# A change to a kernel

A Trainium2 kernel in raw Bass. Each change is traced through the code before it is run; then its result is given, and at the end why.

## The inputs

From the reference program:

~~~python
D_MODEL = 2048
BATCH = 1
SEQ = 256
DEPTH = 2
N_HEADS = 32
HEAD_DIM = 64
SWA_KV_HEADS = 4
SWA_WINDOW = 128
Q_BLOCK = 128
NSA_KV_HEADS = 4
CMP_LEN = 32
CMP_STRIDE = 16
CMP_HIDDEN = 512
SEL_LEN = 64
SEL_TOPK = 16
NSA_WINDOW = 512
D_FF = 5632
CONV_WIDTH = 3
RMS_EPS = 1e-6
MASK_VALUE = -1e30
FORCE_VALUE = 1e30
N_MIXERS = 2
N_SWA_LAYERS = (DEPTH + 1) // 2
N_NSA_LAYERS = DEPTH // 2
SWA_IN = N_HEADS * HEAD_DIM + 2 * SWA_KV_HEADS * HEAD_DIM
NSA_IN = N_HEADS * HEAD_DIM + 6 * NSA_KV_HEADS * HEAD_DIM + 3 * N_HEADS
F32 = jnp.float32
kernel_name = 'hybrid_swa_sink_nsa_convffn'
_drawn_inputs = setup_inputs
def setup_inputs(seed: int = 0) -> dict:
    key = jax.random.key(seed)
    ks = iter(jax.random.split(key, 32))
    def rnd(shape, scale):
        return jax.random.normal(next(ks), shape, jnp.float32) * scale
    HD = N_HEADS * HEAD_DIM
    return {
        'x': rnd((BATCH, SEQ, D_MODEL), 1.0),
        'norm_g': 1.0 + rnd((DEPTH, 4, D_MODEL), 0.02),
        'swa_w_in': rnd((N_SWA_LAYERS, D_MODEL, SWA_IN), D_MODEL ** -0.5),
        'swa_b_in': rnd((N_SWA_LAYERS, SWA_IN), 0.02),
        'swa_sinks': rnd((N_SWA_LAYERS, N_HEADS), 0.5),
        'swa_w_o': rnd((N_SWA_LAYERS, HD, D_MODEL), HD ** -0.5),
        'swa_b_o': rnd((N_SWA_LAYERS, D_MODEL), 0.02),
        'nsa_w_in': rnd((N_NSA_LAYERS, D_MODEL, NSA_IN), D_MODEL ** -0.5),
        'nsa_cmp_pe': rnd((N_NSA_LAYERS, 2, CMP_LEN, HEAD_DIM), 0.1),
        'nsa_cmp_w1': rnd((N_NSA_LAYERS, 2, CMP_LEN * HEAD_DIM, CMP_HIDDEN), (CMP_LEN * HEAD_DIM) ** -0.5),
        'nsa_cmp_b1': rnd((N_NSA_LAYERS, 2, CMP_HIDDEN), 0.02),
        'nsa_cmp_w2': rnd((N_NSA_LAYERS, 2, CMP_HIDDEN, HEAD_DIM), CMP_HIDDEN ** -0.5),
        'nsa_cmp_b2': rnd((N_NSA_LAYERS, 2, HEAD_DIM), 0.02),
        'nsa_w_o': rnd((N_NSA_LAYERS, HD, D_MODEL), HD ** -0.5),
        'ffn_w_gate': rnd((DEPTH, D_MODEL, D_FF), D_MODEL ** -0.5),
        'ffn_w_up': rnd((DEPTH, D_MODEL, D_FF), D_MODEL ** -0.5),
        'ffn_conv_w': rnd((DEPTH, CONV_WIDTH, D_FF), CONV_WIDTH ** -0.5),
        'ffn_conv_b': rnd((DEPTH, D_FF), 0.02),
        'ffn_w_down': rnd((DEPTH, D_FF, D_MODEL), D_FF ** -0.5),
    }
def setup_inputs(seed=0):
    import zlib
    import numpy as np
    out = dict(_drawn_inputs(seed))
    spreads = {}
    factors = {'nsa_cmp_b1': 6.862, 'nsa_cmp_b2': 4.131, 'ffn_conv_b': 3.557}
    for name, (base, spread) in spreads.items():
        noise = np.random.default_rng([zlib.crc32(name.encode()), seed]).standard_normal(out[name].shape)
        drawn = base * np.exp(spread * noise) if base else spread * noise
        out[name] = jnp.asarray(drawn.astype(out[name].dtype))
    for name, factor in factors.items():
        out[name] = (out[name] * factor).astype(out[name].dtype)
    return out
~~~

## The kernel

This version passes the check below. Parts that the changes do not touch are left out, as marked.

~~~python
from contextlib import ExitStack
import numpy as np
import concourse.bass as bass
from concourse import mybir
F32 = mybir.dt.float32
F32R = mybir.dt.float32r
ALU = mybir.AluOpType
ACT = mybir.ActivationFunctionType
P = 128
S = 256
D = 2048
F = 5632
# ... lines 13 to 15 left out
HPG = NH // GROUPS
KT = D // P
FT = F // P
UNIT = 512
UT = UNIT // P
NF = F // UNIT
CK = 2
CW = CK * UNIT
RING = 4
CH = KT // CK
CHF = FT // CK
# ... lines 27 to 31 left out
FAR = 1e30
NO_KEY = 1e20
CAUSAL = S // 2 * 3
TT = S // P
NP = 16
KV0, Q0, O0, FF0, DN0 = 0, 1, 5, 9, 31
KC1, KS1, KW1, WK1, WV1, Q1, O1, FF1, DN1 = 35, 36, 37, 38, 39, 40, 44, 48, 70
UNITS = 74
# ... lines 40 to 46 left out
LAG = 2
FIRST_SLOT = 3
COMPRESSED, COMPRESSED_TURNED = -1, -2
LAST_SLOT = 47
PAIR_ORDER = [(0, c) for c in range(5)] + [(1, 0), (0, 5)] + [(1, c) for c in range(1, 6)] + [(0, 6), (0, 7), (1, 6), (1, 7)]
PARTS = [(0, 0), (0, 1), (1, 0), (1, 1)]
HELD = 3
PAIR_ROWS = 2 * NP
STACK_ROWS = 3 * PAIR_ROWS
STACK_AFTER = {3: (0,), 5: (1,), 7: (2, 3)}
LAST_STACK_BEFORE = {3: (0,), 5: (1,), 7: (2,)}
# ... lines 58 to 63 stand in the diff
    return CH * u + (CHF - CH) * longer
CHUNKS = first_chunk(UNITS)
MIXED_AT = first_chunk(KS1)
def used_up(u, c=CH - 1):
    return MIXED_AT + MIXED.index((u, c)) + 1
# ... lines 69 to 75 stand in the diff
    without += [KS1, KW1, WK1, WV1]
    return UT * sum(v not in without for v in range(u))
# ... lines 78 to 85 left out
def pair_steps():
    per, slots = len(attention_pairs(0)), CH * UT
    last = (GROUPS - 1) * per
    final = 2 * (per + LAG + 1) - 1
    at = [[[] for _ in range(slots)] for _ in range(GROUPS - 1)] + [[[] for _ in range(LAST_SLOT + 1)]]
    for k in range(2 * (GROUPS * per + LAG + 1)):
        m, h = divmod(k, 2)
        if m < last:
            slot = FIRST_SLOT + k * slots // (2 * per)
        else:
            slot = (GROUPS - 1) * slots + FIRST_SLOT + (k - 2 * last) * (LAST_SLOT - FIRST_SLOT) // final
# ... lines 97 to 99 left out
def block_steps():
    unit = CH * UT
# ... lines 102 to 123 left out
def block_pairs(b):
    first = (2 * HPG // 2 + 1) * (b // 4) + 1 + 2 * (b % 4)
# ... lines 126 to 133 left out
def build_program(nc, x, gains, stream, b_in, b_o, sinks, conv, pe, b1, w2, b2k, b2v, w_gates, out):
    with ExitStack() as ctx:
        def sb(name, shape, dt=F32, c=ctx):
            return c.enter_context(nc.sbuf_tensor(name, [P] + shape if isinstance(shape, list) else shape, dt))
        def sem(name):
            return ctx.enter_context(nc.semaphore(name))
        sets = [ctx.enter_context(nc.psum_tensor(f"set{i}", [P, UT, 512], F32)) for i in range(2)]
# ... lines 141 to 143 left out
        norm_banks = [sets[0], sets[1], sets[0], sets[1], sets[1]]
        raw = sb("raw", [RING, CW])
        whi = sb("whi", [RING, CW], F32R)
        wlo = sb("wlo", [RING, CW], F32R)
        x_sb = sb("x_sb", [CH, TT, FC])
# ... lines 149 to 154 stand in the diff
            vc_g = sb("vc_g", [GROUPS, 2, HD], F32R, c)
# ... lines 156 to 180 left out
        spare = sb("spare", [1])
# ... lines 182 to 188 stand in the diff
        with ExitStack() as c:
            hid = sb("hid", [FT, 2 * S], F32R, c)
            gate_in = sb("gate_in", [UT, S + 2], F32, c)
            gate = sb("gate", [UT, S], F32, c)
            cw = sb("cw", [UT, 4], F32, c)
# ... lines 194 to 199 stand in the diff
            with ExitStack() as c2:
                xT = sb("xT", [KT, S], F32, c2)
            with ExitStack() as c2:
                os_ = sb("os", [KT, 2 * S], F32R, c2)
            with ExitStack() as c2:
# ... lines 205 to 259 left out
        raw_in = [sem(f"raw_in{i}") for i in range(RING)]
        hi_ready, lo_ready, chunk_used = sem("hi_ready"), sem("lo_ready"), sem("chunk_used")
        raw_first, hi_first, lo_first = sem("raw_first"), sem("hi_first"), sem("lo_first")
        h_hi_first, h_first = sem("h_hi_first"), sem("h_first")
        half_ready, evacuated = sem("half_ready"), sem("evacuated")
# ... lines 265 to 277 left out
        y_first, y_scaled = sem("y_first"), sem("y_scaled")
# ... lines 279 to 286 left out
        hid_f, hid_hi, hid_ready = sem("hid_f"), sem("hid_hi"), sem("hid_ready")
# ... lines 288 to 297 left out
        vc_rep_hi, turned_low = sem("vc_rep_hi"), sem("turned_low")
# ... lines 299 to 304 stand in the diff
        diag_part, last_x, out_turned, last_copied = sem("diag_part"), sem("last_x"), sem("out_turned"), sem("last_copied")
        def out_bank(t, b):
            return sets[1][:, b, :] if t == 0 else sets[0][:, b, :] if b < 2 else sets[1][:, b - 2, :]
        N_CONST = 9
        def items_before(layer, g=0):
# ... lines 310 to 363 left out
        def _(sp):
# ... lines 365 to 386 left out
            for dst, src in consts:
                sp.dma_start(dst, src).then_inc(const_in, 16)
            turns = stream.rearrange("(n s) p c -> n s p c", s=RING)
            def fetch_run(lo, hi):
                with sp.Fori(0, (hi - lo) // RING) as n:
                    for s in range(RING):
                        sp.wait_ge(lo_ready, n * RING + (lo - RING + s + 1))
                        sp.dma_start(raw[:, s, :], turns[n + lo // RING, s]).then_inc(raw_in[s], 16)
            def fetch_outputs(o):
                for n, (k, c) in enumerate(PAIR_ORDER):
# ... lines 397 to 412 stand in the diff
                else:
                    sp.wait_ge(out_ready, n + 1 - (n == 7))
                sp.dma_start(out[:, 4 * b:4 * b + 4, t * P:(t + 1) * P],
                             out_f[:, 4 * b:4 * b + 4, t * P:(t + 1) * P]).then_inc(out_done, 16)
            sp.wait_ge(out_done, 16 * len(OUT_PARTS))
        @block.gpsimd
        def _(pool):
# ... lines 420 to 433 left out
            def causal(t, window):
                step(nc.gpsimd.affine_select(out=t[:, 0:P], in_=t[:, 0:P], compare_op=ALU.is_ge, fill=FAR,
                                             base=0, pattern=[[-1, P]], channel_multiplier=1))
                last = nc.gpsimd.affine_select(out=t[:, P:], in_=t[:, P:], compare_op=ALU.is_ge, fill=FAR,
# ... lines 438 to 477 left out
            def mask_values():
                for part, at in ((0, slice(0, 2 * PAIR_ROWS)), (1, slice(2 * PAIR_ROWS, STACK_ROWS))):
                    for g in range(GROUPS):
# ... lines 481 to 486 left out
                        pool.wait_ge(v_staged, GROUPS * part + g + 1)
            def stack_pair(g, p):
# ... lines 489 to 491 left out
                own = slice(p * PAIR_ROWS, (p + 1) * PAIR_ROWS)
                for k, part in enumerate((0, 1, 0)):
# ... lines 494 to 499 stand in the diff
                    nc.gpsimd.memset(blocks[0][:, :, :, GROUPS * NC:HD].bitcast(F32), 0.0).then_inc(pads_ready, 1)
                    nc.gpsimd.memset(blocks[1][:, :, :, GROUPS * NC:HD].bitcast(F32), 0.0).then_inc(pads_ready, 1)
                else:
                    pool.wait_ge(chunk_used, 2)
                if layer == 1:
                    pool.wait_ge(chunk_used, MIXED_AT + BLOCK_SPLITS[-1] + 1)
# ... lines 506 to 573 left out
                pool.wait_ge(chunk_used, first_chunk(ff))
                nc.gpsimd.tensor_copy(cw[:].rearrange("p a b -> p (a b)"), conv_sb[:, layer, 0, :]).then_inc(cw_ready, 1)
                with pool.Fori(1, NF) as f:
# ... lines 577 to 582 stand in the diff
            def chunk(c, last_c, g, slot, u, rhs, width, kt0, at, tile_before=None, spread=0):
                w = width
                for j in range(CK):
                    first, final = c == 0 and j == 0, c == last_c and j == CK - 1
                    r = rhs(kt0 + j)
                    def high(t):
                        cols = slice(j * UNIT + t * P, j * UNIT + (t + 1) * P)
                        return mm(sets[set_of(u)][:, t, 0:2 * w], whi[:, slot, cols], r, start=first, stop=final)
                    def low(t):
                        cols = slice(j * UNIT + t * P, j * UNIT + (t + 1) * P)
# ... lines 593 to 606 left out
                    for t in range(UT + 1):
# ... lines 608 to 616 left out
                        if final:
                            if t < UT:
                                low(t)
                            if t > 0:
                                last = high(t - 1)
                        else:
                            if t < UT:
                                high(t)
                            if t > 0:
                                last = low(t - 1)
                last.then_inc(chunk_used, 1)
            def unit(u, source, lp=None, width=S, waits=None, tile_before=None, after_chunk=None, spread=0, done=0):
                n = CH
                v = before_in_set(u)
                more_g, more_e = (lp[0] * lp[1], lp[0] * lp[2]) if lp else (0, 0)
                at = None if v is None else more_e + (UT * v + 1)
                for c in range(done, n):
                    g0 = first_chunk(u) + c
                    if waits:
                        waits(c)
                    chunk(c, n - 1, more_g + g0, g0 % RING, u, lambda kt: source[:, kt, :], width, CK * c, at,
                          tile_before, spread)
# ... lines 639 to 645 stand in the diff
                    turns = [(j, t, i) for j in range(CK) for i in range(3) for t in range(TT)]
                for m, (j, t, i) in enumerate(turns):
                    kt = CK * c + j
                    cols = slice(j * UNIT, (j + 1) * UNIT)
                    if tile_before and m % 3 == 0:
                        tile_before(m // 3)
                    if kt == 0 and i == 0:
                        pe.wait_ge(evacuated, UT * (u if u == O1 else u - 1))
                    if m == 0:
                        pe.wait_ge(lo_ready, g + 1)
                    part = slice(S * (i == 2) + t * P, S * (i == 2) + (t + 1) * P)
                    w = wlo if i == 1 else whi
                    final = kt == CK * n - 1 and i == 2
                    ins = mm(sets[0][:, CK * (k % 2) + t, :], source[:, kt, part], w[:, g % RING, cols],
                             start=kt == 0 and i == 0, stop=final)
# ... lines 661 to 674 stand in the diff
                    yield c, slice(kt * P, (kt + 1) * P), slice(n * P, (n + 1) * P)
# ... lines 676 to 685 left out
            def between_last(t, c, j):
                if (t, c, j) == (1, -1, 0):
# ... lines 688 to 710 stand in the diff
            def output_pair(u, waits, before):
                for n, (k, c) in enumerate(PAIR_ORDER):
                    if (u, k, c) == (O1, 1, 0):
                        pe.wait_ge(scores_read, items_before(1, GROUPS - 1))
                    waits(c)
# ... lines 716 to 740 left out
            def between_norm(n):
                def between(t, c, j):
                    if (t, c, j) == (1, -1, 0):
                        turn_part(n, 0, 0)
                    if (t, c, j) == (1, -1, 1 if n == 1 else 0):
                        turn_part(n, 1, 0)
                return between
            def h_waits(n):
                def waits(c):
                    if n == 0 and c == 0:
                        return
                    if n == 0:
                        turn_x(0, c)
                    elif c + 1 < CH:
                        turn_x(n, c + 1)
                    pe.wait_ge(h_ready, rest_count(n, c))
# ... lines 757 to 1052 left out
            for layer in range(2):
# ... lines 1054 to 1079 left out
                for k in range(2, 4):
                    token_unit(o0 + k, k, os_, between=between_norm(n) if k == 3 else None)
                first_chunks(n, ff)
                unit(ff, hs, waits=h_waits(n), done=CK)
                spread_r(n)
                unit(ff + 1, hs, spread=n)
# ... lines 1086 to 1099 stand in the diff
                for n, (c, f, at) in enumerate(bank_tiles(b)):
                    mm(out_bank(1, b)[:, at], x_sb[:, c, 1, f], ident[:], start=n == 0, stop=False)
# ... lines 1102 to 1111 left out
        def _(act):
            A = nc.scalar.activation
            def split(g0, more=0, turn=0):
                slot = g0 % RING
                act.wait_ge(raw_in[slot], turn + 16 * (g0 // RING + 1))
                if g0 >= RING:
                    act.wait_ge(chunk_used, more + (g0 - RING + 1))
                A(whi[:, slot, :], raw[:, slot, :], ACT.Copy).then_inc(hi_ready, 1)
            def loop_terms(lp):
                return (lp[0] * lp[1], lp[0] * (lp[1] // RING * 16), lp[0] * lp[2]) if lp else (0, 0, 0)
            def unit_first_half(u, lp=None, bias_of=None, scale=1.0, width=S, by_tile=False):
# ... lines 1123 to 1125 left out
                if bias_of is None:
                    if scale == 1.0 and not by_tile:
                        A(half[:, st, :, 0:width], sets[st][:, :, 0:width], ACT.Copy).then_inc(half_ready, UT)
                    else:
                        for t in range(UT):
                            A(half[:, st, t, :], sets[st][:, t, 0:S], ACT.Copy, scale=scale).then_inc(half_ready, 1)
                else:
                    for t in range(UT):
                        A(half[:, st, t, :], sets[st][:, t, 0:S], ACT.Identity, bias=bias_of(t),
# ... lines 1135 to 1150 stand in the diff
                act.wait_ge(total_sq, k + 1)
                A(root[:], sq_total[:], ACT.Sqrt, bias=eps[:], scale=1.0 / D).then_inc(root_ready, 1)
# ... lines 1153 to 1222 left out
            def prenorm(n, gain, u):
# ... lines 1224 to 1231 left out
                for c in range(CK, CH):
# ... lines 1233 to 1235 left out
                    if 3 <= c <= 6:
# ... lines 1237 to 1243 stand in the diff
                        src = sets[0][:, CK * (k % 2) + t, :]
                        if biased:
                            act.wait_ge(evacuated, UT * u + CK * (t + 1))
                            src = y[:, CK * k:CK * (k + 1), t, :]
                        if k > 0:
                            act.wait_ge(y_squared, 8 * n + 2 * (k - 1) + t + 1)
                        else:
                            act.wait_ge(x_squared, 8 * n + 7 + t)
                        dst = unread[:, t, :].rearrange("p (a f) -> p a f", a=CK) if biased else unread[:, t, :]
                        A(dst, src, ACT.Square, accum_out=sq_y[:, t, k:k + 1]).then_inc(y_squared, 1)
                        if k == 3:
                            act.wait_ge(y_squared, 8 * n + 7 + t)
                            act.wait_ge(y_part_ready, n + 1)
                            A(root[:, t:t + 1], sq_y[:, t, 3:4], ACT.Sqrt, bias=y_part[:, t:t + 1],
                              scale=1.0 / D).then_inc(y_root, 1)
                return evac
# ... lines 1260 to 1354 left out
            for layer in range(2):
# ... lines 1356 to 1471 left out
                def ffn_pair(ff, lp, f, first=False):
# ... lines 1473 to 1478 left out
                    A(gate[:], gate[:], ACT.Silu).then_inc(gate_ready, 1)
# ... lines 1480 to 1483 left out
                    act.wait_ge(hid_f, f + (NF * layer + 1))
                    A(hid[:, bass.ds(f * UT, UT), 0:S], gate[:], ACT.Copy).then_inc(hid_hi, 1)
                ffn_pair(ff, None, 0, True)
                with act.Fori(0, NF - 1) as f:
                    ffn_pair(ff + 2, (f, 2 * CH, 2 * UT), f + 1)
# ... lines 1489 to 1496 stand in the diff
                  ACT.Copy).then_inc(out_ready, 1)
            for b in range(2):
                copy_out(0, b, b + 1)
            y_evac(DN1 + 3, 3, 3, (1,))()
# ... lines 1501 to 1505 left out
        def _(dve):
            V = nc.vector
            def split(g0, more=0):
                slot = g0 % RING
                dve.wait_ge(hi_ready, more + (g0 + 1))
                V.tensor_tensor(wlo[:, slot, :], raw[:, slot, :], whi[:, slot, :].bitcast(F32),
                                ALU.subtract).then_inc(lo_ready, 1)
            def loop_terms(lp):
# ... lines 1514 to 1529 stand in the diff
                for t in range(UT):
                    dve.wait_ge(half_ready, more_e + (halves_before(u) + t + 1))
                    b, h = sets[st][:, t, width:2 * width], half[:, st, t, 0:width]
                    if scale is None:
# ... lines 1534 to 1536 left out
                    ins.then_inc(evacuated, 1)
# ... lines 1538 to 1610 left out
            def after_q0_split(c):
# ... lines 1612 to 1624 left out
                if c == RING + 6:
                    dve.wait_ge(v_ready, 1)
                    V.tensor_tensor(v_nat[:, 0, 1, :], v_nat[:, 0, 1, :], v_nat[:, 0, 0, :], ALU.subtract).then_inc(v_parted, 1)
# ... lines 1628 to 1634 stand in the diff
                                ALU.add).then_inc(evacuated, CK)
            def scale_y(u, n, k, t):
                cols = slice(k * UNIT, (k + 1) * UNIT)
# ... lines 1638 to 1644 stand in the diff
                                ALU.mult).then_inc(evacuated, CK)
            def y_evac(u, n, k):
                def evac():
                    if k == 3:
                        return
                    if k == 0:
# ... lines 1651 to 1657 stand in the diff
                        scale_y(u, n, k, t)
                    if k == 2:
                        part_of_y(n)
                return evac
            def add_y(lo, hi, done, by, tiles=(0, 1)):
                for t in tiles:
                    ins = V.scalar_tensor_tensor(x_sb[:, lo:hi, t, :], y[:, lo:hi, t, :], r_token[:, t:t + 1],
                                                 x_sb[:, lo:hi, t, :], ALU.mult, ALU.add)
                if done is not None:
                    ins.then_inc(done, by)
            def last_norm(n, u_last):
# ... lines 1669 to 1679 stand in the diff
                V.tensor_scalar(diag[:, 1, :], ident[:], r_token[:, 1:2], None, ALU.mult).then_inc(diag_part, 1)
# ... lines 1681 to 1696 stand in the diff
                for c in range(CK):
                    add_y(c, c + 1, x_part, 1, (0,))
                scale_y(u_last, n, 3, 0)
# ... lines 1700 to 1715 left out
                if n != 2:
                    scale_y(u_last, n, 3, 1)
                for c, kt in PARTS[2:]:
# ... lines 1719 to 1725 stand in the diff
                low_of_h(n + 1, gain, 2)
# ... lines 1727 to 1901 left out
            for layer in range(2):
# ... lines 1903 to 1993 left out
                def ffn_pair(ff, lp, f, first=False):
# ... lines 1995 to 2026 left out
                    dve.wait_ge(evacuated, more_e + UT * (ff + 2))
                    V.tensor_tensor(up[:, :, 2:], up[:, :, 2:], row_of_r(UT), ALU.mult).then_inc(ffn_scaled, 1)
                    dve.wait_ge(ffn_scaled, scaled + 2)
                    dve.wait_ge(gate_ready, f + (NF * layer + 1))
                    V.tensor_tensor(gate[:], gate[:], up[:, :, 2:], ALU.mult).then_inc(hid_f, 1)
                    dve.wait_ge(hid_hi, f + (NF * layer + 1))
                    V.tensor_tensor(hid[:, bass.ds(f * UT, UT), S:2 * S], gate[:],
                                    hid[:, bass.ds(f * UT, UT), 0:S].bitcast(F32), ALU.subtract).then_inc(hid_ready, 1)
# ... lines 2035 to 2042 stand in the diff
                    last_norm(n + 1, dn + 3)
def kernel(**a):
# ... lines 2045 to 2055 left out
    for layer in range(2):
# ... lines 2057 to 2063 left out
    stream = np.concatenate([p.reshape(-1, P, CW) for p in parts])
# ... lines 2065 to 2091 left out
~~~

## The check

Each version is built for the chip and then run in the instruction-level simulator with its race detector on. The run must end, and the outputs must be finite and agree with the reference within bounds. A version can fail by a data race, a semaphore race, a deadlock, NaN or inf, wrong values, a read of memory that it has not written, or a refusal by the build. The simulator fills memory that was never written with NaN and refuses most reads of bytes that still belong to an earlier tile. The race detector takes semaphore waits and drains, with what follows from them, as order. Queue order serves between TensorE's matmuls and transposes, except in the row-tile case below; on another engine it does not order a compute instruction's write after an earlier compute instruction's read, whatever the distance. It also counts as data races, when nothing orders them, two engines on one PSUM bank and 32-partition quadrant, reads included; two matmuls from different row tiles of one tiling mode into one bank and quadrant; and two Pool instructions in which different Q7 cores both read or both write the same 16 partitions, the cores being counted from each operand's start partition. A wait on an engine's compute instruction covers its earlier compute instructions. Most reads of SBUF or PSUM bytes last written under another tensor's name are refused, padding included.

## Change 1, to the kernel above

~~~diff
--- before.py
+++ after.py
@@ -58,6 +58,18 @@
 LAST_STACK_AFTER = {7: (3,)}
 BLOCK_SPLITS = (8, 10, 12, 14)
 FIRST_PRODUCTS = 10
+FOLDED = range(4, 21, 2)
+PLAIN = [c for c in range(CHF) if c not in FOLDED]
+DOWN_START, DOWN_END = 4, 5
+DOWN_ORDER = [(0, c) for c in PLAIN[:DOWN_START]]
+for q, c in enumerate(FOLDED):
+    DOWN_ORDER += [(0, c), (1, c), (0, PLAIN[DOWN_START + q])]
+    if q < len(FOLDED) - 1:
+        DOWN_ORDER += [(1, PLAIN[q])]
+DOWN_ORDER += [(1, c) for c in PLAIN[-DOWN_END:]]
+FOLDS = len(FOLDED)
+FIRST_FOLD = DOWN_ORDER.index((0, FOLDED[0]))
+DOWN_FIRST_DONE = max(i for i, (k, c) in enumerate(DOWN_ORDER) if k == 0) + 1
 OUT_PARTS = [(0, 0), (0, 1), (0, 2), (0, 3), (1, 0), (1, 1), (1, 2), (1, 3)]
 def first_chunk(u):
     longer = min(max(u - DN0, 0), 4) + min(max(u - DN1, 0), 4)
@@ -69,7 +81,18 @@
 def freed_by(u, c=CH - 1):
     return MIXED.index((u, c)) + RING
 def end_of(u):
-    return first_chunk(u) + 14 if u in (O0, O1) else first_chunk(u + 1)
+    if u in (O0, O1):
+        return first_chunk(u) + 14
+    if u in (DN0, DN0 + 2, DN1, DN1 + 2):
+        return first_chunk(u) + DOWN_FIRST_DONE
+    return first_chunk(u + 1)
+def is_down(u):
+    return DN0 <= u < DN0 + 4 or u >= DN1
+def fold_at(i):
+    n, part = divmod(i - FIRST_FOLD, RING)
+    return n if 0 <= n < FOLDS and part < CK else None
+def folds_before(u):
+    return FOLDS * {DN0: 0, DN0 + 2: 1, DN1: 2, DN1 + 2: 3}[u]
 def halves_before(u):
     without = [b for base in (O0, DN0, O1, DN1) for b in range(base, base + 4)]
     without += [b for base in (Q0, Q1) for b in range(base, base + GROUPS)]
@@ -149,6 +172,10 @@
         with ExitStack() as c:
             half = sb("half", [2, UT, S], F32, c)
         with ExitStack() as c:
+            fold_w = sb("fold_w", [4, UNIT], F32, c)
+        with ExitStack() as c:
+            fold_w_lo = sb("fold_w_lo", [4, UNIT], F32R, c)
+        with ExitStack() as c:
             turned = sb("turned", [2, 2, CAUSAL], F32, c)
             with ExitStack() as c2:
                 bo_last = sb("bo_last", [UNIT], F32, c2)
@@ -182,7 +209,12 @@
         with ExitStack() as c:
             hs = sb("hs", [KT, 2 * S], F32R, c)
         with ExitStack() as c:
-            bo_rows = sb("bo_rows", [D], F32, c)
+            with ExitStack() as c2:
+                bo_rows = sb("bo_rows", [D], F32, c2)
+            with ExitStack() as c2:
+                fold_w_hi = sb("fold_w_hi", [3, UNIT], F32R, c2)
+                hid_sum = sb("hid_sum", [CK, S], F32, c2)
+            sb("hold_bo", [D], F32, c)
             gain_rows = sb("gain_rows", [D], F32, c)
             y = sb("y", [CH, TT, FC], F32, c)
         sb("hold_h", [KT * 2 * S], F32R)
@@ -194,6 +226,11 @@
         with ExitStack() as c:
             sb("under_squares", [FT, 2 * S], F32, c)
             unread = sb("unread", [TT, UNIT], F32, c)
+            fold_h_hi = sb("fold_h_hi", [4, P], F32R, c)
+            with ExitStack() as c2:
+                fold_h = sb("fold_h", [4, P], F32, c2)
+            with ExitStack() as c2:
+                fold_h_lo = sb("fold_h_lo", [4, P], F32R, c2)
         with ExitStack() as c:
             out_f = sb("out_f", [KT, S], F32, c)
         with ExitStack() as c:
@@ -299,6 +336,9 @@
         v_parted, rows_merged, turned_masked = sem("v_parted"), sem("rows_merged"), sem("turned_masked")
         cmp_made, vc_rep_ready, v_staged, cmp_step = sem("cmp_made"), sem("vc_rep_ready"), sem("v_staged"), sem("cmp_step")
         stacked = sem("stacked")
+        fold_w_made, fold_w_high, fold_w_low = sem("fold_w_made"), sem("fold_w_high"), sem("fold_w_low")
+        fold_h_step, fold_h_made, fold_h_high, fold_h_low = sem("fold_h_step"), sem("fold_h_made"), sem("fold_h_high"), sem("fold_h_low")
+        fold_used, shares_summed = sem("fold_used"), sem("shares_summed")
         summed, ffn_scaled = sem("summed"), sem("ffn_scaled")
         passed_dve, passed_pool = sem("passed_dve"), sem("passed_pool")
         out_ready, out_done = sem("out_ready"), sem("out_done")
@@ -397,16 +437,30 @@
                     g = first_chunk(o) + n
                     sp.wait_ge(lo_ready, g - RING + 1)
                     sp.dma_start(raw[:, g % RING, :], stream[first_chunk(o + k) + c]).then_inc(raw_in[g % RING], 16)
+            def fetch_down(u):
+                for i, (k, c) in enumerate(DOWN_ORDER):
+                    g = first_chunk(u) + i
+                    before = fold_at(i - RING)
+                    if before is None:
+                        sp.wait_ge(lo_ready, g - RING + 1)
+                    else:
+                        sp.wait_ge(fold_w_made, 4 * (folds_before(u) + before + 1))
+                        sp.wait_ge(lo_ready, first_chunk(u) + FIRST_FOLD + RING * before + CK)
+                    sp.dma_start(raw[:, g % RING, :], stream[first_chunk(u + k) + c]).then_inc(raw_in[g % RING], 16)
             fetch_run(2 * RING, first_chunk(O0))
             fetch_outputs(O0)
-            fetch_run(first_chunk(O0 + 2), MIXED_AT)
+            fetch_run(first_chunk(O0 + 2), first_chunk(DN0))
+            fetch_down(DN0)
+            fetch_down(DN0 + 2)
             for n, (u, c) in enumerate(MIXED):
                 g = MIXED_AT + n
                 sp.wait_ge(lo_ready, g - RING + 1)
                 sp.dma_start(raw[:, g % RING, :], stream[first_chunk(u) + c]).then_inc(raw_in[g % RING], 16)
             fetch_run(MIXED_AT + len(MIXED), first_chunk(O1))
             fetch_outputs(O1)
-            fetch_run(first_chunk(O1 + 2), CHUNKS)
+            fetch_run(first_chunk(O1 + 2), first_chunk(DN1))
+            fetch_down(DN1)
+            fetch_down(DN1 + 2)
             for n, (t, b) in enumerate(OUT_PARTS):
                 if (t, b) == (1, 2):
                     sp.wait_ge(last_copied, 1)
@@ -494,6 +548,41 @@
                     nc.gpsimd.tensor_copy(stack_c[k * PAIR_ROWS:(k + 1) * PAIR_ROWS, p, :],
                                           turned_c[own, part, :]).then_inc(stacked, 1)
                     pool.wait_ge(stacked, 3 * (UT * g + p) + k + 1)
+            def fold_operands(u, n):
+                q = folds_before(u) + n
+                turns = (first_chunk(u) + FIRST_FOLD + RING * n) // RING + 1
+                kt = CK * FOLDED[n]
+                h11, h21 = hid_sum[:, 0, 0:P], hid_sum[:, 0, P:S]
+                h12, h22 = hid_sum[:, 1, 0:P], hid_sum[:, 1, P:S]
+                w11, w21 = raw[:, 0, 0:UNIT], raw[:, 0, UNIT:CW]
+                w12, w22 = raw[:, 1, 0:UNIT], raw[:, 1, UNIT:CW]
+                nc.gpsimd.tensor_tensor(hid_sum[:], hid[:, kt:kt + CK, 0:S].bitcast(F32),
+                                        hid[:, kt:kt + CK, S:2 * S].bitcast(F32), ALU.add).then_inc(fold_h_step, 1)
+                pool.wait_ge(raw_in[0], 16 * turns)
+                pool.wait_ge(raw_in[1], 16 * turns)
+                if q > 0:
+                    pool.wait_ge(fold_used, 5 * (q - 1) + 2)
+                nc.gpsimd.tensor_tensor(fold_w[:, 0], w22, w12, ALU.subtract).then_inc(fold_w_made, 1)
+                if q > 0:
+                    pool.wait_ge(fold_used, 5 * (q - 1) + 4)
+                pool.wait_ge(fold_h_step, 3 * q + 1)
+                nc.gpsimd.tensor_tensor(fold_h[:, 0], h21, h22, ALU.add).then_inc(fold_h_step, 1)
+                nc.gpsimd.tensor_tensor(fold_h[:, 2], h11, h21, ALU.subtract)
+                pool.wait_ge(fold_h_step, 3 * q + 2)
+                nc.gpsimd.tensor_tensor(fold_h[:, 1], fold_h[:, 0], h11, ALU.subtract).then_inc(fold_h_step, 1)
+                pool.wait_ge(fold_h_step, 3 * q + 3)
+                nc.gpsimd.tensor_tensor(fold_h[:, 3], h12, fold_h[:, 1], ALU.subtract).then_inc(fold_h_made, 1)
+                if q > 0:
+                    pool.wait_ge(fold_w_low, 4 * (q - 1) + 2)
+                nc.gpsimd.tensor_tensor(fold_w[:, 1], w12, w11, ALU.subtract).then_inc(fold_w_made, 1)
+                pool.wait_ge(fold_w_made, 4 * q + 2)
+                if q > 0:
+                    pool.wait_ge(fold_used, 5 * (q - 1) + 4)
+                nc.gpsimd.tensor_tensor(fold_w[:, 2], w22, fold_w[:, 1], ALU.subtract).then_inc(fold_w_made, 1)
+                pool.wait_ge(fold_w_made, 4 * q + 3)
+                if q > 0:
+                    pool.wait_ge(fold_used, 5 * (q - 1) + 5)
+                nc.gpsimd.tensor_tensor(fold_w[:, 3], w21, fold_w[:, 2], ALU.subtract).then_inc(fold_w_made, 1)
             for layer in range(2):
                 if layer == 1:
                     pool.wait_ge(chunk_used, first_chunk(KC1))
@@ -577,6 +666,13 @@
                     pool.wait_ge(conv_step, f * 3 + layer * 3 * NF)
                     nc.gpsimd.tensor_copy(cw[:].rearrange("p a b -> p (a b)"),
                                           conv_sb[:, layer, f, :]).then_inc(cw_ready, 1)
+                dn = DN0 if layer == 0 else DN1
+                pool.wait_ge(chunk_used, first_chunk(dn))
+                pool.wait_ge(evacuated, UT * dn)
+                pool.wait_ge(hid_ready, NF * (layer + 1))
+                for u in (dn, dn + 2):
+                    for n in range(FOLDS):
+                        fold_operands(u, n)
         @block.tensor
         def _(pe):
             mm = nc.tensor.matmul
@@ -639,7 +735,7 @@
                     if after_chunk:
                         after_chunk(c)
             def token_chunk(u, k, source, c, g, tile_before=None):
-                n = CHF if source is hid else CH
+                n = CH
                 if c == n - 1:
                     turns = [(j, t, i) for t in range(TT) for j in range(CK) for i in range(3)]
                 else:
@@ -661,14 +757,80 @@
                     if final and t == 0:
                         ins.then_inc(y_first, 1)
                 ins.then_inc(chunk_used, 1)
-            def token_unit(u, k, source, waits=None, between=None):
-                n = CHF if source is hid else CH
-                for c in range(n - HELD if between else n):
-                    if waits:
-                        waits(c)
+            def token_unit(u, k, source, between=None):
+                for c in range(CH - HELD if between else CH):
                     token_chunk(u, k, source, c, first_chunk(u) + c)
                 if between:
-                    last_chunks(u, k, source, n, between)
+                    last_chunks(u, k, source, [(first_chunk(u) + c, c) for c in range(CH - HELD, CH)], between)
+            def plain_down(u, k, c, g, first, last):
+                if last:
+                    turns = [(j, t, i) for t in range(TT) for j in range(CK) for i in range(3)]
+                else:
+                    turns = [(j, t, i) for j in range(CK) for i in range(3) for t in range(TT)]
+                if first:
+                    pe.wait_ge(evacuated, UT * (u - 1))
+                pe.wait_ge(lo_ready, g + 1)
+                for j, t, i in turns:
+                    cols = slice(j * UNIT, (j + 1) * UNIT)
+                    part = slice(S * (i == 2) + t * P, S * (i == 2) + (t + 1) * P)
+                    w = wlo if i == 1 else whi
+                    final = last and j == CK - 1 and i == 2
+                    starts = first and j == 0 and i == 0 and (k, t) != (1, 0)
+                    ins = mm(sets[0][:, CK * k + t, :], hid[:, CK * c + j, part], w[:, g % RING, cols], start=starts, stop=final)
+                    if final and t == 0:
+                        ins.then_inc(y_first, 1)
+                ins.then_inc(chunk_used, 1)
+            def folded_down(u, n, g):
+                q = folds_before(u) + n
+                kt = CK * FOLDED[n]
+                first, final = n == 0, n == FOLDS - 1
+                def product(bank, h_hi, h_lo, w_hi, w_lo, start, stop):
+                    mm(bank, h_hi, w_hi, start=start, stop=False)
+                    mm(bank, h_hi, w_lo, start=False, stop=False)
+                    return mm(bank, h_lo, w_hi, start=False, stop=stop)
+                def share(b, i, w_hi, w_lo):
+                    return product(sets[1][:, b, :], fold_h_hi[:, i], fold_h_lo[:, i], w_hi, w_lo, first, final)
+                def tile(j, t):
+                    return hid[:, kt + j, t * P:(t + 1) * P], hid[:, kt + j, S + t * P:S + (t + 1) * P]
+                upper, lower = slice(0, UNIT), slice(UNIT, CW)
+                if first:
+                    pe.wait_ge(evacuated, UT * u)
+                    if u in (DN0 + 2, DN1 + 2):
+                        pe.wait_ge(shares_summed, 5 * (q // FOLDS))
+                pe.wait_ge(lo_ready, g + CK)
+                pe.wait_ge(fold_h_low, q + 1)
+                product(sets[0][:, 2, :], fold_h_hi[:, 3], fold_h_lo[:, 3], whi[:, 1, lower], wlo[:, 1, lower],
+                        first, False).then_inc(fold_used, 1)
+                pe.wait_ge(fold_w_low, 4 * q + 1)
+                share(3, 2, fold_w_hi[:, 0], fold_w_lo[:, 0]).then_inc(fold_used, 1)
+                pe.wait_ge(fold_w_low, 4 * q + 2)
+                share(2, 0, whi[:, 1, upper], wlo[:, 1, upper]).then_inc(fold_used, 1)
+                pe.wait_ge(fold_w_low, 4 * q + 3)
+                share(1, 1, fold_w_hi[:, 1], fold_w_lo[:, 2]).then_inc(fold_used, 1)
+                pe.wait_ge(fold_w_low, 4 * q + 4)
+                product(sets[0][:, 1, :], *tile(1, 1), fold_w_hi[:, 2], fold_w_lo[:, 3], False, False).then_inc(fold_used, 1)
+                product(sets[1][:, 0, :], *tile(0, 0), whi[:, 0, upper], wlo[:, 0, upper], first, final)
+                product(sets[0][:, 0, :], *tile(1, 0), whi[:, 0, lower], wlo[:, 0, lower], False, False).then_inc(chunk_used, CK)
+            def down_pair(u, layer, between=None):
+                held = len(DOWN_ORDER) - HELD
+                for i, (k, c) in enumerate(DOWN_ORDER):
+                    g = first_chunk(u) + i
+                    if between and i >= held:
+                        break
+                    if u in (DN0, DN1):
+                        if i == 0:
+                            pe.wait_ge(hid_ready, NF * layer + NF - 2)
+                        elif c // 2 >= NF - 2:
+                            pe.wait_ge(hid_ready, NF * layer + c // 2 + 1)
+                    n = fold_at(i)
+                    if n is None:
+                        last = i + 1 in (DOWN_FIRST_DONE, len(DOWN_ORDER))
+                        plain_down(u + k, k, c, g, (k, c) in ((0, 0), (1, 0)), last)
+                    elif k == 0:
+                        folded_down(u, n, g)
+                if between:
+                    last_chunks(u + 1, 1, hid, [(first_chunk(u) + i, DOWN_ORDER[i][1]) for i in range(held, len(DOWN_ORDER))],
+                                between)
             def bank_tiles(b):
                 for n in range(2 * CK):
                     c, kt = 2 * b + n // CK, n % CK
@@ -688,23 +850,23 @@
                     last_bank(0, 0)
                 if (t, c, j) == (1, -1, 1):
                     last_bank(0, 1)
-            def last_chunks(u, k, source, n, between):
+            def last_chunks(u, k, source, held, between):
                 for t in range(TT):
-                    for c in range(n - HELD, n):
-                        g = first_chunk(u) + c
+                    for m, (g, c) in enumerate(held):
+                        last = m == len(held) - 1
                         if t == 0:
                             pe.wait_ge(lo_ready, g + 1)
                         for j in range(CK):
-                            between(t, c - n, j)
+                            between(t, m - len(held), j)
                             kt = CK * c + j
                             cols = slice(j * UNIT, (j + 1) * UNIT)
                             for i in range(3):
                                 part = slice(S * (i == 2) + t * P, S * (i == 2) + (t + 1) * P)
                                 w = wlo if i == 1 else whi
-                                final = kt == CK * n - 1 and i == 2
+                                final = last and j == CK - 1 and i == 2
                                 ins = mm(sets[0][:, CK * (k % 2) + t, :], source[:, kt, part], w[:, g % RING, cols],
                                          start=False, stop=final)
-                        if t == 0 and c == n - 1:
+                        if t == 0 and last:
                             ins.then_inc(y_first, 1)
                         if t == 1:
                             ins.then_inc(chunk_used, 1)
@@ -1086,14 +1248,8 @@
                 with pe.Fori(0, NF - 1) as f:
                     for u in (ff + 2, ff + 3):
                         unit(u, hs, lp=(f, 2 * CH, 2 * UT))
-                def hid_waits(c):
-                    if c % 2 == 0 and c // 2 >= NF - 2:
-                        pe.wait_ge(hid_ready, NF * layer + c // 2 + 1)
-                    elif c == 0:
-                        pe.wait_ge(hid_ready, NF * layer + NF - 2)
-                for k in range(4):
-                    token_unit(dn + k, k, hid, hid_waits if k == 0 else None,
-                               None if k < 3 else between_last if layer else between_norm(n + 1))
+                down_pair(dn, layer)
+                down_pair(dn + 2, layer, between_last if layer else between_norm(n + 1))
             last_bank(0, 2)
             last_bank(0, 3)
             for b in range(SUMMED_BANKS):
@@ -1135,16 +1291,46 @@
                           scale=scale).then_inc(half_ready, 1)
             def unit(u, evac, lp=None, done=RING, after_split=None, norm_next=False):
                 more, turn, _ = loop_terms(lp)
-                n = CHF if (DN0 <= u < DN0 + 4 or u >= DN1) else CH
+                n = CH
                 g0 = first_chunk(u)
-                last = u == UNITS - 1
-                for c in range(done, n + (0 if last else 1 if norm_next else RING - 1)):
+                for c in range(done, n + (1 if norm_next else RING - 1)):
                     split(g0 + c, more, turn)
                     if after_split:
                         after_split(c)
                 evac()
                 if not norm_next:
                     split(g0 + n + RING - 1, more, turn)
+            def fold_w_split(q, i):
+                act.wait_ge(fold_w_made, 4 * q + i + 1)
+                A(whi[:, 1, 0:UNIT] if i == 1 else fold_w_hi[:, (0, None, 1, 2)[i]], fold_w[:, i], ACT.Copy).then_inc(fold_w_high, 1)
+            def fold_split(u, n):
+                q = folds_before(u) + n
+                g = first_chunk(u) + FIRST_FOLD + RING * n
+                fold_w_split(q, 0)
+                act.wait_ge(fold_h_made, q + 1)
+                A(fold_h_hi[:], fold_h[:], ACT.Copy).then_inc(fold_h_high, 1)
+                for slot in range(CK):
+                    act.wait_ge(raw_in[slot], 16 * (g // RING + 1))
+                act.wait_ge(chunk_used, g - RING + CK)
+                A(whi[:, 1, UNIT:CW], raw[:, 1, UNIT:CW], ACT.Copy)
+                A(whi[:, 0, :], raw[:, 0, :], ACT.Copy).then_inc(hi_ready, CK)
+                fold_w_split(q, 1)
+                fold_w_split(q, 2)
+                split(g + CK)
+                fold_w_split(q, 3)
+                split(g + CK + 1)
+            def down_pair(u, evacs, norm_next=False):
+                g0, n = first_chunk(u), len(DOWN_ORDER)
+                for f in range(FOLDS):
+                    fold_split(u, f)
+                for i in range(FIRST_FOLD + RING * FOLDS, DOWN_FIRST_DONE + RING - 1):
+                    split(g0 + i)
+                evacs[0]()
+                for i in range(DOWN_FIRST_DONE + RING - 1, n if u == DN1 + 2 else n + 1 if norm_next else n + RING - 1):
+                    split(g0 + i)
+                evacs[1]()
+                if not norm_next:
+                    split(g0 + n + RING - 1)
             def load_sqrt():
                 A(spare[:], eps[:], ACT.Sqrt)
             def take_root(k):
@@ -1237,7 +1423,7 @@
                         square_x(n, c - 3)
                 take_root(n)
             def y_evac(u, n, k, tiles=(0, 1)):
-                biased = O0 <= u < O0 + 4
+                biased = O0 <= u < O0 + 4 or is_down(u)
                 def evac():
                     for t in tiles:
                         act.wait_ge(y_first if t == 0 else chunk_used, 4 * n + k + 1 if t == 0 else end_of(u))
@@ -1489,8 +1675,9 @@
                 act.wait_ge(chunk_used, first_chunk(dn))
                 act.dma_start(gain_rows[:], rows[n + 1].partition_broadcast(P)).then_inc(rows_in, 16)
                 load_sqrt()
-                for k in range(4):
-                    unit(dn + k, y_evac(dn + k, n + 1, k, (0,) if k == 3 else (0, 1)), norm_next=k == 3)
+                for k in (0, 2):
+                    down_pair(dn + k, [y_evac(dn + k, n + 1, k), y_evac(dn + k + 1, n + 1, k + 1, (0,) if k == 2 else (0, 1))],
+                              norm_next=k == 2)
             def copy_out(t, b, turned):
                 act.wait_ge(out_turned, turned)
                 A(out_f[:, 4 * b:4 * b + 4, t * P:(t + 1) * P], out_bank(t, b).rearrange("p (a s) -> p a s", s=P),
@@ -1514,16 +1701,65 @@
                 return (lp[0] * lp[1], lp[0] * lp[2]) if lp else (0, 0)
             def unit(u, evac, lp=None, done=RING, after_split=None, norm_next=False):
                 more, _ = loop_terms(lp)
-                n = CHF if (DN0 <= u < DN0 + 4 or u >= DN1) else CH
+                n = CH
                 g0 = first_chunk(u)
-                last = u == UNITS - 1
-                for c in range(done, n + (0 if last else 1 if norm_next else RING - 1)):
+                for c in range(done, n + (1 if norm_next else RING - 1)):
                     split(g0 + c, more)
                     if after_split:
                         after_split(c)
                 evac()
                 if not norm_next:
                     split(g0 + n + RING - 1, more)
+            def fold_w_split(q, i):
+                dve.wait_ge(fold_w_high, 4 * q + i + 1)
+                if i == 2:
+                    dve.wait_ge(fold_w_made, 4 * (q + 1))
+                high = whi[:, 1, 0:UNIT] if i == 1 else fold_w_hi[:, (0, None, 1, 2)[i]]
+                V.tensor_tensor(wlo[:, 1, 0:UNIT] if i == 1 else fold_w_lo[:, i], fold_w[:, i], high.bitcast(F32),
+                                ALU.subtract).then_inc(fold_w_low, 1)
+            def fold_split(u, n):
+                q = folds_before(u) + n
+                g = first_chunk(u) + FIRST_FOLD + RING * n
+                fold_w_split(q, 0)
+                dve.wait_ge(fold_h_high, q + 1)
+                V.tensor_tensor(fold_h_lo[:], fold_h[:], fold_h_hi[:].bitcast(F32), ALU.subtract).then_inc(fold_h_low, 1)
+                dve.wait_ge(hi_ready, g + CK)
+                V.tensor_tensor(wlo[:, 1, UNIT:CW], raw[:, 1, UNIT:CW], whi[:, 1, UNIT:CW].bitcast(F32), ALU.subtract)
+                V.tensor_tensor(wlo[:, 0, :], raw[:, 0, :], whi[:, 0, :].bitcast(F32), ALU.subtract).then_inc(lo_ready, CK)
+                fold_w_split(q, 1)
+                split(g + CK)
+                fold_w_split(q, 2)
+                fold_w_split(q, 3)
+                split(g + CK + 1)
+            def sum_shares(u):
+                k = 0 if u in (DN0, DN1) else 2
+                done = 5 * (folds_before(u) // FOLDS)
+                def part(k, t):
+                    return y[:, CK * k:CK * (k + 1), t, :]
+                def share(b):
+                    return sets[1][:, b, :].rearrange("p (a f) -> p a f", a=CK)
+                dve.wait_ge(chunk_used, first_chunk(u) + FIRST_FOLD + RING * (FOLDS - 1) + CK)
+                V.tensor_copy(part(k, 0), share(0)).then_inc(shares_summed, 1)
+                dve.wait_ge(shares_summed, done + 1)
+                V.tensor_tensor(part(k + 1, 0), share(1), part(k, 0), ALU.add).then_inc(shares_summed, 1)
+                dve.wait_ge(shares_summed, done + 2)
+                V.tensor_tensor(part(k, 1), share(3), part(k + 1, 0), ALU.add).then_inc(shares_summed, 1)
+                dve.wait_ge(shares_summed, done + 3)
+                V.tensor_tensor(part(k + 1, 1), share(2), part(k, 1), ALU.add).then_inc(shares_summed, 1)
+                V.tensor_tensor(part(k + 1, 0), share(2), part(k + 1, 0), ALU.add).then_inc(shares_summed, 1)
+            def down_pair(u, evacs, norm_next=False):
+                g0, n = first_chunk(u), len(DOWN_ORDER)
+                for f in range(FOLDS):
+                    fold_split(u, f)
+                for i in range(FIRST_FOLD + RING * FOLDS, DOWN_FIRST_DONE + RING - 1):
+                    split(g0 + i)
+                sum_shares(u)
+                evacs[0]()
+                for i in range(DOWN_FIRST_DONE + RING - 1, n if u == DN1 + 2 else n + 1 if norm_next else n + RING - 1):
+                    split(g0 + i)
+                evacs[1]()
+                if not norm_next:
+                    split(g0 + n + RING - 1)
             def add_halves(u, dst, lp=None, scale=None, width=S):
                 _, more_e = loop_terms(lp)
                 st = set_of(u)
@@ -1628,7 +1864,11 @@
             def row_of_r(tiles):
                 return rnorm[:].unsqueeze(1).to_broadcast([P, tiles, S])
             def bias_y(u, n, k, t):
-                bias_row = (bo_last[:] if k == 3 else bo_rows[:, k * UNIT:(k + 1) * UNIT]).rearrange("p (a f) -> p a f", a=CK)
+                if is_down(u):
+                    dve.wait_ge(shares_summed, 5 * (2 * (u >= DN1) + k // 2 + 1))
+                    bias_row = y[:, CK * k:CK * (k + 1), t, :]
+                else:
+                    bias_row = (bo_last[:] if k == 3 else bo_rows[:, k * UNIT:(k + 1) * UNIT]).rearrange("p (a f) -> p a f", a=CK)
                 dve.wait_ge(y_first if t == 0 else chunk_used, 4 * n + k + 1 if t == 0 else end_of(u))
                 V.tensor_tensor(y[:, CK * k:CK * (k + 1), t, :],
                                 sets[0][:, CK * (k % 2) + t, :].rearrange("p (a f) -> p a f", a=CK), bias_row,
@@ -1638,7 +1878,7 @@
                 gain = gain_rows[:, cols].rearrange("p (a f) -> p a f", a=CK)
                 part = y[:, CK * k:CK * (k + 1), t, :]
                 dve.wait_ge(y_squared, 8 * n + 2 * k + t + 1)
-                if O0 <= u < O0 + 4:
+                if O0 <= u < O0 + 4 or is_down(u):
                     V.tensor_tensor(part, part, gain, ALU.mult).then_inc(y_scaled, 1)
                     return
                 V.tensor_tensor(part, sets[0][:, CK * (k % 2) + t, :].rearrange("p (a f) -> p a f", a=CK), gain,
@@ -1651,7 +1891,7 @@
                         dve.wait_ge(rows_in, 16 * (n + 1))
                         if u == O0:
                             dve.wait_ge(bo_in, 32)
-                    if O0 <= u < O0 + 4:
+                    if O0 <= u < O0 + 4 or is_down(u):
                         for t in range(TT):
                             bias_y(u, n, k, t)
                     for t in range(TT if k < 3 else 1):
@@ -1669,11 +1909,14 @@
                 def add_last(c, t):
                     V.scalar_tensor_tensor(x_sb[:, c, t, :], y[:, c, t, :], r_token[:, t:t + 1], x_sb[:, c, t, :], ALU.mult,
                                            ALU.add).then_inc(last_x, 1)
+                bias_y(u_last, n, 3, 0)
+                dve.wait_ge(y_scaled, 22)
                 inverse_of_y(n, 0)
                 for c in range(6):
                     add_last(c, 0)
                 scale_y(u_last, n, 3, 0)
-                dve.wait_ge(evacuated, UT * u_last + CK)
+                bias_y(u_last, n, 3, 1)
+                dve.wait_ge(y_scaled, 23)
                 for c in range(6, CH):
                     add_last(c, 0)
                 inverse_of_y(n, 1)
@@ -1681,16 +1924,16 @@
                 for c in range(CK * SUMMED_BANKS, CH):
                     if c == 6:
                         scale_y(u_last, n, 3, 1)
-                        dve.wait_ge(evacuated, UT * (u_last + 1))
+                        dve.wait_ge(y_scaled, 24)
                     add_last(c, 1)
                 dve.wait_ge(out_turned, 7)
                 V.tensor_copy(out_f[:, 8:12, P:2 * P], out_bank(1, 2).rearrange("p (a s) -> p a s", s=P)).then_inc(last_copied, 1)
             def norms(n, u_last, gain, u):
                 g0 = first_chunk(u)
-                biased = n == 0
+                biased = n < 2
                 if biased:
                     bias_y(u_last, n, 3, 0)
-                    dve.wait_ge(y_scaled, 6)
+                    dve.wait_ge(y_scaled, 8 * n + 6)
                 else:
                     dve.wait_ge(evacuated, UT * u_last)
                 inverse_of_y(n, 0)
@@ -1719,7 +1962,7 @@
                     low_of_part(n + 1, gain, c, kt, 1)
                 split(g0 + 1)
                 if biased:
-                    dve.wait_ge(y_scaled, 8)
+                    dve.wait_ge(y_scaled, 8 * n + 8)
                 else:
                     dve.wait_ge(evacuated, UT * (u_last + 1))
                 add_y(3, 4, x_ready, 1, (1,))
@@ -2035,8 +2278,8 @@
                 ffn_pair(ff, None, 0, True)
                 with dve.Fori(0, NF - 1) as f:
                     ffn_pair(ff + 2, (f, 2 * CH, 2 * UT), f + 1)
-                for k in range(4):
-                    unit(dn + k, y_evac(dn + k, n + 1, k), norm_next=k == 3)
+                for k in (0, 2):
+                    down_pair(dn + k, [y_evac(dn + k, n + 1, k), y_evac(dn + k + 1, n + 1, k + 1)], norm_next=k == 2)
                 if layer == 0:
                     norms(n + 1, dn + 3, 4, KC1)
                 else:
~~~

### Trace

1. The hunks in order.
 - Constants: `FOLDED`, `PLAIN`, `DOWN_ORDER`, `fold_at`, `folds_before`, `end_of`, `is_down`.
 - SBUF: `fold_w` and `fold_w_lo` at the place of `half`; `fold_w_hi` and `hid_sum` under `bo_rows`; `fold_h_hi`, `fold_h`, `fold_h_lo` after `unread`.
 - Nine semaphores.
 - SP: `fetch_down`, and the `fetch_run` bounds around DN0 and DN1.
 - Pool: `fold_operands`.
 - PE: `plain_down`, `folded_down`, `down_pair`, `last_chunks` with a held list.
 - ACT: `fold_split`, `down_pair`, the biased `y_evac`.
 - DVE: `fold_split`, `sum_shares`, `bias_y`, `scale_y`, `last_norm`, `norms`.

2. The order. `FOLDED` is 4, 6, ..., 20, nine entries; `PLAIN` has 13. `DOWN_ORDER` has 4 + 27 + 8 + 5 = 44 entries, two units of 22. `FIRST_FOLD` is 4 and folds sit at positions 4+4n and 5+4n, the last at 36 and 37. (0, 21) is at 38, so `DOWN_FIRST_DONE` is 39. `first_chunk` gives DN0 = 248, DN0+2 = 292, DN1 = 616, DN1+2 = 660, all multiples of 4, so folds use slots 0 and 1. The counts agree.

3. The algebra. `fold_h` holds S1, S2, S3, S4 and `fold_w` holds T3, T1, T2 and w21-T2. Shares 0 to 3 of `sets[1]` get P1, P6, P5, P7; banks 2, 1, 0 of `sets[0]` get P3, P4, P2. `sum_shares` forms P1, P1+P6, P1+P6+P7, that plus P5, and P1+P6+P5: the four Winograd outputs, each placed in its own `part(k, t)`. Bank 2 is started by P3 of fold 0 at position 4, and the first plain (1, 0) comes at position 7 with `(k, t) != (1, 0)` withholding a second start. As the Trainium skill says of PSUM, a second start in a bank would lose the partial sum; that is avoided. Values are right.

4. Does an in-place alias lose data? `fold_w_lo[:, 2]` overwrites `fold_w[:, 2]`, which Pool still reads for `fold_w[:, 3]`. DVE has `if i == 2: dve.wait_ge(fold_w_made, 4 * (q + 1))`, which is after that read. `fold_w[:, 1]` has its low part in `wlo[:, 1, 0:UNIT]`, so `fold_w[:, 2]` reads it intact. `fold_h` is rewritten whole each fold before any read. Closed.

5. Is Pool's reuse ordered? `hid_sum` at fold q is written after the readers of q-1, because `pool.wait_ge(fold_w_made, 4 * q + 3)` in q-1 covers Pool's earlier instructions. `fold_h` waits `fold_used` 5(q-1)+4, after P3, P7, P5 and P6. `fold_w[:, 0]` waits 5(q-1)+2, `[:, 2]` 5(q-1)+4, `[:, 3]` 5(q-1)+5, each the count of its last matmul. Before fold 0, Pool waits `chunk_used`, `evacuated` and `hid_ready`, which free `hs`, `half` and `gate`. Closed.

6. Sizes. `fold_w_hi` 6144 + `hid_sum` 2048 = 8192, the size of `bo_rows`, kept by `hold_bo`. `fold_h` ends 8192 bytes past the `hid` area, where `gate_in`, `gate` and `cw` take 4128 + 4096 + 64 = 8288. No growth.

7. Ring within a pair. At fold q with g its first chunk, ACT waits `chunk_used` g-2, the count after the previous fold; DVE gives `lo_ready` g+2 and PE waits that. SP refills slots 0 and 1 after `fold_w_made` 4(q+1) and `lo_ready` g+2, so Pool, ACT and DVE have read `raw`. At position 39 the nine fold groups are finished, and the plain splits resume at 40. No cycle here.

8. PSUM between pairs. For DN0+2, fold 0 waits `evacuated` 4*33 and `shares_summed` 5, so banks 2 and 3 and the shares of the first pair are read. `y_scaled` grows by 8 in n = 0, 1 and 3, so 14, 16, 22, 23 and 24 fit.

9. SP's whole sequence, by chunk number. Before: `fetch_run(first_chunk(O0 + 2), MIXED_AT)`. O0+2 = 7 gives 56; `MIXED_AT = first_chunk(KS1)` with KS1 = 36 gives 8*36 + 14*4 = 344. That run took chunks 56 to 343. After: `fetch_run(..., first_chunk(DN0))` takes 56 to 247, `fetch_down(DN0)` 248 to 291, `fetch_down(DN0 + 2)` 292 to 335. Then the MIXED loop starts with `g = MIXED_AT + n`, so 344. Which line fetches 336 to 343?

10. `first_chunk(KC1)` with KC1 = 35 is 280 + 56 = 336, so these eight chunks are unit KC1. Could `MIXED` hold them? Its contents are in omitted lines, but its first transfer is numbered 344 and the old run already covered 336 to 343, so the loop begins after them. The hunk is contiguous from `fetch_run(2 * RING, ...)` to the `OUT_PARTS` loop, and no line in it takes 336 to 343.

11. The consequence by counts. Slot 0's last load is chunk 332, so `raw_in[0]` ends at 16 * 84. ACT's `down_pair(..., norm_next=True)` for DN0+2 splits `g0 + n` = 292 + 44 = 336 before `evacs[1]()`; `act.wait_ge(raw_in[slot], turn + 16 * (g0 // RING + 1))` asks 16 * 85. Only a further transfer to slot 0 can supply that.

12. SP's next slot 0 transfer is g = 344, behind `sp.wait_ge(lo_ready, g - RING + 1)` = 341. `lo_ready` comes from DVE after `hi_ready` from ACT, and with ACT stopped at chunk 336 it ends at 336. So SP waits for DVE, DVE for ACT, and ACT for SP. The cycle does not depend on timing.

13. The layer 1 side: `fetch_run(first_chunk(O1 + 2), first_chunk(DN1))` is 424 to 615, then 616 to 659 and 660 to 703, and `CHUNKS` = 704. No gap there; the fault is only at KC1.

14. Weighing: the folds, aliases and evacuations trace cleanly, and nothing certain was found before the end of the first down projection. The missing KC1 chunks stop ACT, DVE and SP on every schedule. The forecast is a deadlock at chunk 336.

Verdict before the run: it deadlocks (chance of passing: 3 in 100).

### Result

The version deadlocked.

~~~text
DeadlockException: Deadlock detected!
simulate(): machine quiescent with 31 timeline(s) still parked — deadlock:
  core 0 I-12283: parked on SemWait { wait: SyncWait { sync_type: semaphore, id: 100, ant_name: Some("raw_in0"), wait_mode: sem_ge_imm, wait_value: Some(1360), wait_reg: None }, receive_overhead_ns: 4 }
  core 0 I-15158: parked on SemWait { wait: SyncWait { sync_type: semaphore, id: 104, ant_name: Some("hi_ready"), wait_mode: sem_ge_imm, wait_value: Some(337), wait_reg: None }, receive_overhead_ns: 7 }
  core 0 I-1621: parked on SemWait { wait: SyncWait { sync_type: semaphore, id: 106, ant_name: Some("chunk_used"), wait_mode: sem_ge_imm, wait_value: Some(336), wait_reg: None }, receive_overhead_ns: 35 }
  core 0 I-415: parked on SemWait { wait: SyncWait { sync_type: semaphore, id: 105, ant_name: Some("lo_ready"), wait_mode: sem_ge_imm, wait_value: Some(341), wait_reg: None }, receive_overhead_ns: 0 }
  core 0 I-6272: parked on SemWait { wait: SyncWait { sync_type: semaphore, id: 135, ant_name: Some("x_part"), wait_mode: sem_ge_imm, wait_value: Some(5), wait_reg: None }, receive_overhead_ns: 29 }
[cut]
~~~

## Trying a fix

Steps 9 to 12 found this fault. The message shows `raw_in0` parked at 1360 = 16 * 85, `hi_ready` at 337 and `lo_ready` at 341. A repair has to fetch KC1's chunks 336 to 343 between `fetch_down(DN0 + 2)` and the `MIXED` loop.

~~~diff
--- before.py
+++ after.py
@@ -453,4 +453,5 @@
             fetch_down(DN0)
             fetch_down(DN0 + 2)
+            fetch_run(first_chunk(KC1), MIXED_AT)
             for n, (u, c) in enumerate(MIXED):
                 g = MIXED_AT + n
~~~

The new run covers 336 to 343 in two full turns of `RING`, and its first wait, `lo_ready` 333, comes after the plain chunk 332. `raw_in[0]` then reaches 1360 and the `MIXED` loop resumes at 344 with its old counts. No space is added. The risk is a race or refusal that the deadlock hid in layer 1 or in `last_norm`; the printed counts of `y_scaled`, `shares_summed` and `fold_used` agree, so a pass is likelier. Chance of passing: 77 in 100.

The patched version passed the check.

The run confirms that `fetch_run(first_chunk(KC1), MIXED_AT)` cures the deadlock, and that nothing behind it fails in the simulator; the patched version was not run on a chip. It gives up no fold. Each added load waits only for the `lo_ready` count that frees its ring slot, as in the passing kernel. Layer 1 needs no such line, since chunk 704 is `CHUNKS`. The try guessed at no left-out line.

## Why change 1 failed

A wait for a count is met only by increments that some instruction issues; this rule comes from the code. Before the change one `fetch_run` ran unbroken up to `MIXED_AT`, so unit KC1 was loaded without a line of its own.

A chip would hang too (not run): these are the program's own semaphore waits, and the Trainium skill's page on debugging hangs names unsatisfiable waits as a cause.

The trace in hindsight. The verdict was right. Steps 9 to 12 decided it, and they hold.

Two statements are false. Step 3 calls the sums of `sum_shares` "the four Winograd outputs"; only P1+P6+P7+P5 is a whole one, while the other three still lack P2, P3 or P4, which lie in banks 0, 2 and 1 of `sets[0]` and which `bias_y` adds afterwards, with the plain products. Step 4: "`fold_h` is rewritten whole each fold before any read". Pool forms `fold_h[:, 1]` by reading `fold_h[:, 0]` while `fold_h[:, 1]` and `fold_h[:, 3]` are still unwritten in that fold; what holds is that each slice is rewritten before it is itself read.

Step 10 met the left-out `MIXED` list but needed only its first transfer number. The deadlock settles nothing about the folds after it; the patched version, which differs by one line, supports them in the simulator.

To carry over. When a fetch run over a range of chunks is cut into pieces, list the first and last chunk of every piece and check that they meet, including units that lie between the rewritten part and the next loop.
